# A change to a kernel

A Trainium2 kernel in raw Bass. Each change is traced through the code before it is run; then its result is given, and at the end why.

## The inputs

From the reference program:

~~~python
D_MODEL = 1024
BATCH = 1
SEQ = 256
DEPTH = 2
GRID_W = 64
CTX_LEN = 256
HEAD_DIM = 64
RW_HEADS = 8
RW_DIM = RW_HEADS * HEAD_DIM
LORA_W = 64
LORA_A = 64
LORA_V = 32
LORA_G = 128
ATT_HEADS = 8
KV_HEADS = 2
GROUP = ATT_HEADS // KV_HEADS
ATT_DIM = ATT_HEADS * HEAD_DIM
KV_DIM = KV_HEADS * HEAD_DIM
WINDOW = 128
BLOCK_Q = 128
SPAN = BLOCK_Q + 2 * WINDOW
ATT_SCALE = HEAD_DIM ** -0.5
ROPE_THETA = 10000.0
RW_IN = 3 * RW_DIM + LORA_W + LORA_A + LORA_G
ATT_IN = ATT_DIM + 2 * KV_DIM
N_IN = RW_IN + ATT_IN + 2 * D_MODEL
RW_SPLITS = [RW_DIM, 2 * RW_DIM, 3 * RW_DIM, 3 * RW_DIM + LORA_W, 3 * RW_DIM + LORA_W + LORA_A]
D_FF = 2816
N_EXPERTS = 8
TOP_K = 2
D_FF_EXPERT = 3584
N_DENSE = (DEPTH + 1) // 2
N_MOE = DEPTH // 2
N_VRES = DEPTH - 1
RMS_EPS = 1e-6
GN_EPS = 64e-5
NEG_INF = -1e30
kernel_name = 'hybrid_rwkv7_swa_moe_dit_block'
~~~

The reference program's inputs, by name, type and shape:

~~~text
x: float32 [1, 256, 1024]
c: float32 [1, 1024]
ctx: float32 [1, 256, 1024]
c_ctx: float32 [1024]
norm1: float32 [2, 1024]
norm2: float32 [2, 1024]
w_mod: float32 [2, 1024, 6144]
b_mod: float32 [2, 6144]
w_in: float32 [2, 1024, 4608]
tshift: float32 [2, 2, 1792]
w0: float32 [2, 2, 512]
w_decay_up: float32 [2, 2, 64, 512]
a0: float32 [2, 2, 512]
w_iclr_up: float32 [2, 2, 64, 512]
v0: float32 [1, 512]
w_vres_down: float32 [1, 1024, 32]
w_vres_up: float32 [1, 32, 512]
w_gate_up: float32 [2, 128, 512]
k_k: float32 [2, 512]
k_a: float32 [2, 512]
r_k: float32 [2, 8, 64]
lnx_g: float32 [2, 512]
lnx_b: float32 [2, 512]
q_norm: float32 [2, 64]
k_norm: float32 [2, 64]
sink: float32 [2, 8]
w_br_rwkv: float32 [2, 512, 1024]
w_br_attn: float32 [2, 512, 1024]
w_out: float32 [2, 1024, 1024]
ffn_gate: float32 [1, 1024, 2816]
ffn_up: float32 [1, 1024, 2816]
ffn_down: float32 [1, 2816, 1024]
router: float32 [1, 1024, 8]
moe_gate: float32 [1, 8, 1024, 3584]
moe_up: float32 [1, 8, 1024, 3584]
moe_down: float32 [1, 8, 3584, 1024]
~~~

## The kernel

This version passes the check below. Parts that the changes do not touch are left out, as marked.

~~~python
import numpy as np
import concourse.bass as bass
from concourse import mybir
from contextlib import ExitStack
P = 128
D = 1024
KT = D // P
CTX = LAT = 256
T = CTX + LAT
HD = 64
CH = 64
NCH = CTX // CH
# ... lines 13 to 39 left out
for _name, _w in [("ident", 128), ("strict", 256), ("incl", 256), ("level", 6 * 2 * 128), ("cos", 256), ("sin", 256), ("rot", 128),
                  ("bones", 128), ("bmean", 128), ("mean", 128), ("ones", 128), ("before", 128), ("amask", 512),
# ... lines 42 to 45 left out
def constants():
# ... lines 47 to 54 left out
    put("strict", np.stack([fwd, fwd.T], 1))
    put("incl", np.stack([fwd | (s == t), fwd.T | (s == t)], 1))
    lv = []
    for k in range(6):
        n = 1 << k
        m = (s // (2 * n) == t // (2 * n)) & ((s // n) % 2 == 0) & ((t // n) % 2 == 1)
        lv.append(np.stack([m, m.T], 1))
# ... lines 62 to 68 left out
    put("cos", np.tile(np.cos(ang).T, (2, 1)))
    put("sin", np.tile(np.sin(ang).T, (2, 1)))
# ... lines 71 to 80 left out
    put("mean", np.full((P, P), 1.0 / D))
# ... lines 82 to 93 left out
class Signal:
    def __init__(self, sem, name, book):
        self.sem, self.name, self.book, self.n = sem, name, book, 0
    def done(self, ins, *key):
        ins.then_inc(self.sem, 1)
        self.n += 1
        if key:
            self.book[(self.name,) + key] = self.n
# ... lines 102 to 105 left out
def build(nc, a, out, x_mid, vf_mid, h_mid, book):
# ... lines 107 to 113 left out
    with ctx:
        def sb(name, n, dt=f32):
            return ctx.enter_context(nc.sbuf_tensor(name, [P, n], dt))
# ... lines 117 to 120 left out
        nrm = sb("nrm", 32)
        rstd = sb("rstd", 512)
        csil = sb("csil", KT * 32)
        ctrl = sb("ctrl", 16, i32)
        small = sb("small", 256)
        tidx = sb("tidx", 16, u32)
        sizes = [("hbuf", KT * T), ("work", WORK), ("proj", 14 * T), ("yatt", NB * T), ("mw", 2304)]
        H_AT, W_AT, P_AT, Y_AT = (sum(n_ for _, n_ in sizes[:i]) for i in range(4))
        with ExitStack() as layers:
            hbuf, work, proj, yatt, mw = (layers.enter_context(nc.sbuf_tensor(n_, [P, w_], f32)) for n_, w_ in sizes)
        f32r = mybir.dt.float32r
        def over(*parts):
            made, at = {}, 0
            with ExitStack() as s:
                for name, place, n_ in parts:
                    if place > at:
                        s.enter_context(nc.sbuf_tensor("below_" + name, [P, place - at], f32))
# ... lines 138 to 141 left out
        R = over(("in_w", W_AT + 4096, 4 * BLOCK), ("in_h", W_AT + 10240, 12 * T), ("in_h2", W_AT + 17408, 4 * T), ("in_w2", Y_AT, 2 * BLOCK))
        R.update(over(("mo_h_lo", H_AT, KT * T), ("mo_m_lo", W_AT + 4096, KT * T), ("mo_w2", W_AT + 10240, 2 * BLOCK),
                      ("mo_h_hi", W_AT + 12288, KT * T), ("mo_w", W_AT + 16384, 3 * BLOCK), ("mo_w3", P_AT, BLOCK),
                      *((f"mo_m_hi{i}", P_AT + (3 + 3 * i) * T, 2 * T) for i in range(NB))))
        R.update(over(("gu_h_lo", H_AT, KT * T), ("gu_w2", W_AT + 17408, BLOCK), ("gu_h_hi", P_AT, KT * T),
                      ("gu_w", P_AT + KT * T, 3 * BLOCK), ("gu_w3", Y_AT, 2 * BLOCK)))
        sb("kept", KT * T + MOE_F32)
# ... lines 149 to 151 left out
        bank = [ctx.enter_context(nc.psum_tensor(f"bank{i}", [P, 512], f32)) for i in range(8)]
        def sem(name):
            return ctx.enter_context(nc.semaphore(name))
        pe_done = Signal(sem("pe_done"), "pe", book)
        act_done = Signal(sem("act_done"), "act", book)
        dve_done = Signal(sem("dve_done"), "dve", book)
        pool_done = Signal(sem("pool_done"), "pool", book)
        ring_full = [sem(f"ring_full{i}") for i in range(NS)]
        const_loaded, par_loaded, mw_loaded, x_loaded, c_loaded = (sem(n) for n in
                                                                   ("const_loaded", "par_loaded", "mw_loaded", "x_loaded", "c_loaded"))
        x_stored, vf_stored, vf_loaded, out_stored = (sem(n) for n in ("x_stored", "vf_stored", "vf_loaded", "out_stored"))
        h_stored, h_free, h_loaded = (sem(n) for n in ("h_stored", "h_free", "h_loaded"))
        X = {n: sem("moe_" + n) for n in ("key", "key2", "gat", "xg", "gt", "gtc", "silu", "act", "tr", "trc", "trl", "yc", "xl", "hi", "lo", "wused", "sc", "add", "zero")}
        def C(name, *dims):
            v = co[:, CO[name][0]:CO[name][1]]
            return v if not dims else v.rearrange("p (a b) -> p a b", a=dims[0])
        ident = C("ident")
        strict = C("strict", 2)
        incl = C("incl", 2)
        level = C("level", 12)
        amask = C("amask", 2)
# ... lines 173 to 175 left out
        def wk(off, n, *dims):
            v = work[:, off:off + n]
            if len(dims) == 1:
                return v.rearrange("p (a b) -> p a b", a=dims[0])
            if len(dims) == 2:
                return v.rearrange("p (a b c) -> p a b c", a=dims[0], b=dims[1])
            return v
        h3 = hbuf[:, :].rearrange("p (k t) -> p k t", k=KT)
        pr = proj[:, :].rearrange("p (k t) -> p k t", k=14)
        ya = yatt[:, :].rearrange("p (k t) -> p k t", k=NB)
        x3 = wk(0, 4096, KT)
# ... lines 187 to 226 left out
        def h_parts(stage, l, k):
            c0, nt = cols(l)
            at = slice(T * k, T * k + T)
            if stage == "mg":
                return R["mo_h_hi"][:, T * k:T * k + nt], R["mo_h_lo"][:, T * k + c0:T * k + c0 + nt]
            if stage == "wo":
                return R[f"mo_m_hi{k // 2}"][:, T * (k % 2):T * (k % 2) + nt], R["mo_m_lo"][:, T * k:T * k + nt]
            if stage == "in":
                return R["in_h"][:, at], R["in_h"][:, T * (KT + k):T * (KT + k) + T] if k < 4 else R["in_h2"][:, T * (k - 4):T * (k - 4) + T]
# ... lines 236 to 258 left out
        def mod_beside(place, i):
            if place == "proj":
# ... lines 261 to 267 left out
        soft = lambda u: small[:, 8 * (u % 3):8 * (u % 3) + 8]
# ... lines 269 to 281 left out
        def hb(off, n, *dims):
            v = hbuf[:, off:off + n]
# ... lines 284 to 313 left out
        def cols(l):
            return (0, T) if l == 0 else (CTX, LAT)
# ... lines 316 to 332 left out
        def _(sp):
# ... lines 334 to 361 left out
            sp.dma_start(out, x3[:, :, CTX:T]).then_inc(out_stored, 16)
            sp.wait_ge(out_stored, 16)
        @block.tensor
        def _(pe):
            seen = {}
            def need(sig, *key):
                n = sig.count(*key)
                if seen.get(sig.name, 0) < n:
                    seen[sig.name] = n
                    pe.wait_ge(sig.sem, n)
            def mm(o_, lhsT, rhs, start=True, stop=True, **kw):
                return pe.matmul(o_, lhsT, rhs, start=start, stop=stop, **kw)
# ... lines 374 to 380 left out
            def mod_rows(l, n):
                w = next_item()[:, :].rearrange("p (k c) -> p k c", k=KT)
                cs3 = csil[:, :].rearrange("p (k c) -> p k c", k=KT)
                before = (l, n - 1 if l == 0 and n >= 8 else n - 2)
                if before[1] >= 0:
                    need(dve_done, "modt", *before)
                for k in range(KT):
                    g = k % 4
                    ins = mm(mod_bank(l, n)[32 * g:32 * g + 32, :], cs3[:, k, :], w[:, k, :], start=(k < 4), stop=(k >= 4),
                             tile_position=(0, 32 * g), skip_group_check=True)
                pe_done.done(ins, "modrow", l, n)
                item_done()
            def split_product(o_, stage, l, i):
# ... lines 394 to 400 left out
                    mm(o_, wh[:, k, :], hh, start=(k == 0), stop=False)
                    mm(o_, wl[:, k, :], hh, start=False, stop=False)
                    ins = mm(o_, wh[:, k, :], hl, start=False, stop=(k == KT - 1))
                pe_done.done(ins, "used", stage, l, i)
                if what != "mg" and i % 4 == 3:
                    taken[0] += 1
            def mod_turn(l, n):
                need(act_done, "modrow", l, n)
                for j in range(4):
                    ins = mm(mod_bank(l, n)[:, 2 * j:2 * j + 2], mod_row(n)[:, 128 * j:128 * j + 128], C("sel"))
                pe_done.done(ins, "modt", l, n)
            def mod_step(place, i):
                starts, ends = mod_beside(place, i)
                if ends:
# ... lines 415 to 433 stand in the diff
                        if bi >= 4:
                            need(act_done, "proj", l, bi - 4)
                        else:
                            need(act_done, "rms1", l)
                        split_product(bank[bi % 4][:, :], "in", l, bi)
                        pe_done.mark("proj", l, bi)
                        i = norm_at(bi)
                        if i is not None:
                            need(act_done, "qsq", l, i)
                            if i >= 1:
                                need(act_done, "qrms", l, i - 1)
                            pe_done.done(mm(bank[4][:, :], C("bmean"), wk(3072 + 512 * (i % 2), 512)), "qms", l, i)
                        i = norm_at(bi - 1)
                        if i is not None:
# ... lines 448 to 450 left out
                            pe_done.done(mm(bank[5][:, 0:256], C("rot"), att[:, i, CTX:T]), "qrot", l, i)
                        if l == 0:
                            mod_step("proj", bi)
                for tb in range(4):
                    if tb == 0:
                        need(act_done, "proj", l, 19)
                        need(dve_done, "qrot", l, 4)
                    ins = pe.transpose(bank[4][:, 128 * tb:128 * tb + 128], att[:, 5, 128 * tb:128 * tb + 128], ident)
                pe_done.done(ins, "vtok", l)
# ... lines 460 to 462 left out
                def score(u):
# ... lines 464 to 472 left out
                    pe_done.done(ins, "score", l, u)
                def turn_probs(u):
# ... lines 475 to 480 left out
                    pe_done.done(ins, "pT", l, u)
                def times_values(u):
# ... lines 483 to 490 left out
                    pe_done.done(ins, "pv", l, u)
# ... lines 492 to 500 left out
                if l == 1:
                    pe.wait_ge(mw_loaded, 32)
                    need(act_done, "yatt", 1, NB - 1)
                    for k in range(KT):
                        ins = mm(bank[7][0:32, :], mvd[:, k, :], h3[:, k, :], start=(k == 0), stop=(k == KT - 1))
                    pe_done.done(ins, "vdown")
                    need(act_done, "vdown")
                    for b in range(NB):
                        if b >= 1:
                            need(act_done, "vsig", b - 1)
                        pe_done.done(mm(bank[7][:, :], mvu[0:32, P * b:P * b + P], rstd[0:32, :]), "vup", b)
                pe.wait_ge(mw_loaded, 16 * (l + 1))
                def head(jn, i):
                    _, b, q = jn
                    q0 = 256 * q
                    if i == 1:
                        need(act_done, "kksq", *jn)
                        pe_done.done(mm(bank[6][:, 256:512], C("bones"), j_sq), "kkss", *jn)
                    if i == 2:
# ... lines 520 to 524 left out
                        pe_done.done(ins, "lora", *jn)
                    if i == 4:
                        need(dve_done, "coef", *jn)
                        need(act_done, "sig", *jn)
                        pe_done.done(mm(bank[7][:, 0:256], C("bones"), j_rs), "coef", *jn)
                def post(jn, i):
# ... lines 531 to 533 left out
                    if i == 0:
                        need(act_done, "y", *jn)
                        pe_done.done(mm(bank[7][:, 0:256], C("bmean"), j_Y), "ymean", *jn)
                    if i == 1:
                        need(act_done, "ysq", *jn)
                        pe_done.done(mm(bank[7][:, 256:512], C("bmean"), j_sqp), "yvar", *jn)
                        pe_done.done(mm(bank[6][:, 0:256], mgate[:, P * b:P * b + P], pr[:, 1, 256 * q:256 * q + 256]), "gate", *jn)
# ... lines 541 to 547 left out
                for jn, prev, nxt in layer_jobs(l):
# ... lines 549 to 558 left out
                    for w_, src in enumerate((j_K, j_B)):
                        for s in range(8):
# ... lines 561 to 564 left out
                            if s % 2:
                                pe_done.done(ins, "gram", *jn, w_, s // 2)
                    n = 0
                    for src, m_ in ((j_K, 8), (j_B, 8), (j_v, 4)):
                        for g in range(m_ // 4):
# ... lines 570 to 575 left out
                            pe_done.done(ins, "tok", *jn, n)
                            n += 1
                    for lv in range(6):
                        for d in range(2):
                            need(pool_done, "um", *jn, lv, d)
                            if lv == 0:
                                for c in range(4):
                                    ins = pe.transpose(bank[3 * d][:, 128 * c:128 * c + 128], j_Um[:, 4 * d + c, :], ident)
                                pe_done.done(ins, "x", *jn, lv, d)
# ... lines 585 to 589 left out
                            pe_done.done(ins, "x", *jn, lv, d)
                        if lv == 0:
                            continue
                        for d in range(2):
# ... lines 594 to 601 left out
                            pe_done.done(ins, "mn", *jn, lv, d)
# ... lines 603 to 609 left out
                    for c in range(NCH):
                        for d in range(2):
# ... lines 612 to 619 left out
                            pe_done.done(mm(bank[3 * d][:, 0:128], j_kap[:, s, :], j_S[:, d, :], start=False), "R", *jn, c, d)
# ... lines 621 to 627 left out
                        for d in range(2):
# ... lines 629 to 631 left out
                            pe_done.done(mm(bank[3 * d][:, 128:256], j_N[:, s, :], j_R[:, d, :]), "U", *jn, c, d)
                        for d in range(2):
# ... lines 634 to 637 left out
                            pe_done.done(mm(bank[3 * d][:, 256:384], j_Bt[:, s, :], j_Un[:, d, :], start=False), "state", *jn, c, d)
                            if emit:
                                ins = mm(bank[6][:, 128 * ch:128 * ch + 128], j_Un[:, d, :], j_Qb[:, s, :], start=False,
                                         stop=(c == NCH - 1 and d == 1), skip_group_check=True)
                                pe_done.done(ins, "y", *jn, c, d)
# ... lines 643 to 647 left out
                for n in range(KT):
# ... lines 649 to 655 left out
                    for g in range(2):
# ... lines 657 to 659 left out
                        pe_done.done(ins, "mb", l, n, g)
# ... lines 661 to 671 left out
                for k in range(KT):
# ... lines 673 to 675 left out
                    ins = mm(bank[0][:, 0:nt], C("mean"), wk(12288 + 512 * k, nt), start=(k == 0), stop=(k == KT - 1))
                pe_done.done(ins, "ms2", l)
# ... lines 678 to 680 left out
                if l == 0:
                    need(act_done, "rms2", l)
                    for n in range(11):
# ... lines 684 to 689 left out
                        mod_step("ffn", n)
                    for n in range(KT):
# ... lines 692 to 694 left out
                        if n >= 2:
                            need(dve_done, "res2", n - 2)
                        for k in range(NFF):
                            ins = mm(bank[n % 2][:, :], w[:, k, :], wk(4096 + 512 * k, 512), start=(k == 0), stop=(k == NFF - 1))
                        pe_done.done(ins, "dn", n)
                        item_done()
                        mod_step("ffn", 11 + n)
                else:
                    w = next_item()[:, 0:64].rearrange("p (k e) -> p k e", k=KT)
                    for tb in range(2):
                        for k in range(KT):
                            ins = mm(bank[1][:, 8 * tb:8 * tb + 8], h3[:, k, CTX + P * tb:CTX + P * tb + P], w[:, k, :],
                                     start=(k == 0), stop=(k == KT - 1))
                    pe_done.done(ins, "logits")
                    item_done()
                    for tb in range(2):
                        for g in range(2):
                            for k in range(4):
                                ins = pe.transpose(bank[4 + 2 * tb + g][:, 128 * k:128 * k + 128],
                                                   h3[:, 4 * g + k, CTX + P * tb:CTX + P * tb + P], ident)
                            pe_done.done(ins, "htok", tb, g)
                    need(dve_done, "mask")
                    rmask = rt[:, 0:16].rearrange("p (t e) -> p t e", t=2)
                    mm(bank[0][:, 0:8], C("before"), rmask[:, 0, :]).then_inc(X["wused"], 1)
                    mm(bank[0][:, 8:16], C("before"), rmask[:, 1, :], stop=False).then_inc(X["wused"], 1)
                    mm(bank[0][:, 8:16], C("ones"), rmask[:, 0, :], start=False).then_inc(X["wused"], 1)
                    mm(bank[0][:, 16:24], C("ones"), rmask[:, 0, :], stop=False)
                    pe_done.done(mm(bank[0][:, 16:24], C("ones"), rmask[:, 1, :], start=False), "rank")
# ... lines 723 to 751 left out
                    with pe.Fori(0, jobs_here) as j:
                        pe.wait_ge(X["xl"], j * 2 + 2)
                        def transposes(c):
# ... lines 755 to 757 left out
                            else:
                                pe.wait_ge(X["add"], j * 4 + 1)
# ... lines 760 to 766 left out
                        for kind, c in order:
                            for half in range(2):
                                u = unit(kind, c, half)
                                if kind == "d" and half == 0:
                                    pe.wait_ge(X["trl"], j * EC + (c + 1))
                                    if c == 0:
                                        pe.wait_ge(X["add"], j * 4 + 4)
# ... lines 774 to 801 left out
                            if (kind, c) == ("d", EC - 2):
                                transposes(EC - 1)
                                gather(j + 1, 1)
                    scatter(jobs_here)
        @block.scalar
        def _(act):
            seen = {}
            def need(sig, *key):
                n = sig.count(*key)
                if seen.get(sig.name, 0) < n:
                    seen[sig.name] = n
                    act.wait_ge(sig.sem, n)
            def af(o_, i_, f, *key, **kw):
                act_done.done(act.activation(o_, i_, f, **kw), *key)
# ... lines 816 to 824 stand in the diff
            cs3 = csil[:, :].rearrange("p (k c) -> p k c", k=KT)
            af(cs3[:, :, 0:2], rstd[:, 0:16].rearrange("p (k c) -> p k c", k=KT), ACT.Silu, "csil")
            def mod_rows(l, n):
                need(pe_done, "modrow", l, n)
                if n >= 2:
                    need(pe_done, "modt", l, n - 2)
                af(mod_row(n), mod_bank(l, n)[:, :], ACT.Copy, "modrow", l, n)
            def mod_step(place, i):
                starts, _ = mod_beside(place, i)
                if starts:
                    mod_rows(*starts)
            def high_part(stage, l, i):
                if i >= blocks_of[stage]:
                    return
                j, place, _ = block_item(stage, l, i)
                if place == 0:
                    act.wait_ge(ring_full[j % NS], 16 * (j // NS + 1))
                if i >= DB:
                    need(pe_done, "used", stage, l, i - DB)
                af(block_parts(stage, i)[0], raw_block(stage, l, i), ACT.Copy, "whi", stage, l, i)
            def modulated(stage, l):
                i = 0 if stage == "in" else 1
                for k in range(KT + 1):
                    if k < KT:
                        need(dve_done, "xr", stage, l, k)
                        af(h3[:, k, 0:CTX], h3[:, k, 0:CTX], ACT.Identity, "hctx", stage, l, k,
                           scale=nrm[:, 16 * i + 2 * k + 1:16 * i + 2 * k + 2], bias=modv[:, 24 * i + k, 1:2])
                    if k >= 1:
                        need(act_done, "hctx", stage, l, k - 1)
                        need(dve_done, "hlat", stage, l, k - 1)
                        af(h_parts(stage, l, k - 1)[0], h3[:, k - 1, :], ACT.Copy, "hhi", stage, l, k - 1)
# ... lines 856 to 871 stand in the diff
                        need(dve_done, "qn", l, i - 1)
                    if i < 4:
                        af(rstd[:, :], bank[4][:, :], ACT.Sqrt, "qrms", l, i, scale=float(HD), bias=small[:, 243:244])
                    else:
                        af(rstd[:, :], bank[4][:, :], ACT.Sqrt, "qrms", l, i, bias=small[:, 240:241])
                for bi in range(20):
                    high_part("in", l, bi + 2)
                    need(pe_done, "proj", l, bi)
                    if 2 <= bi < 8:
                        if l == 1 and bi == 2:
                            act.wait_ge(x_stored, 16)
                        src = [4, 5, 0, 1, 2, 3][bi - 2]
                        af(att[:, src, :], bank[bi % 4][:, :], ACT.Copy, "proj", l, bi)
                    else:
# ... lines 886 to 889 left out
                        af(pad[:, :, 1:257], bank[bi % 4][:, :].rearrange("p (a b) -> p a b", a=2), ACT.Copy, "proj", l, bi)
# ... lines 891 to 896 left out
                    if i is not None:
                        if i >= 2:
                            need(pe_done, "qms", l, i - 2)
                        af(wk(3072 + 512 * (i % 2), 512), att[:, i, :], ACT.Square, "qsq", l, i)
# ... lines 901 to 903 left out
                    if l == 0:
                        mod_step("proj", bi)
# ... lines 906 to 908 left out
                for u in range(len(units) + 3):
                    if u < len(units):
# ... lines 911 to 915 left out
                        af(probs(u, nk), score_bank(u)[:, 0:128 * nk], ACT.Exp, bias=soft(u)[:, 1:2], accum_out=soft(u)[:, 2:3])
                        af(soft(u)[:, 3:4], V("sink", b + 4 * hh), ACT.Exp, "exp", l, u, bias=soft(u)[:, 1:2])
# ... lines 918 to 933 left out
                if l == 1:
                    need(pe_done, "vdown")
                    af(rstd[0:32, :], bank[7][0:32, :], ACT.Copy, "vdown")
                    for b in range(NB):
# ... lines 938 to 940 left out
                        af(wk(512 * (b % 2), 512), bank[7][:, :], ACT.Sigmoid, "vsig", b, bias=V("v0", b))
                def head(jn, i):
                    _, b, q = jn
                    if i == 0:
                        need(dve_done, "kkt", *jn)
                        af(j_sq, j_kkt, ACT.Square, "kksq", *jn)
                    if i == 1:
                        need(pe_done, "kkss", *jn)
                        af(j_rs, bank[6][:, 256:512], ACT.Sqrt, "kkrms", *jn, bias=small[:, 241:242])
                    if i == 2:
                        need(pe_done, "lora", *jn)
                        for d in range(2):
                            af(j_lw[:, d, :], bank[7][:, 256 * d:256 * d + 256], ACT.Sigmoid, bias=V("w0", 4 * d + b))
                        for d in range(2):
                            af(j_ic[:, d, :], bank[6][:, 256 * d:256 * d + 256], ACT.Sigmoid, "sig", *jn, bias=V("a0", 4 * d + b))
                    if i == 3:
                        need(dve_done, "cum", *jn)
                        af(jj_P[turn(jn)], j_L, ACT.Exp)
                        af(j_Q, j_L, ACT.Exp, "decay", *jn, scale=-1.0)
# ... lines 960 to 966 left out
                        need(dve_done, "kr", *jn)
                        for h in range(2):
                            af(jj_kap[turn(jn)][64 * h:64 * h + 64, :, 64 * h:64 * h + 64], jj_kr[turn(jn)][64 * h:64 * h + 64, :, 0, :],
                               ACT.Copy, "bd", *jn)
                def post(jn, i):
                    if not emits(jn):
                        return
                    if i == 0:
                        need(dve_done, "yc", *jn)
                        af(j_sqp, j_Y, ACT.Square, "ysq", *jn)
                    if i == 1:
                        need(pe_done, "yvar", *jn)
                        af(j_rsp, bank[7][:, 256:512], ACT.Sqrt, "yrms", *jn, bias=small[:, 242:243])
                first = layer_jobs(l)[0][0]
# ... lines 981 to 987 stand in the diff
                need(pool_done, "zeroed", l)
                for i in range(4):
                    head(first, i)
                for c in range(4):
                    spread(first, c)
                for jn, prev, nxt in layer_jobs(l):
                    b, q = jn[1:]
                    for n in range(5):
                        need(pe_done, "tok", *jn, n)
                        dst = [j_Kt[:, 0:4, :], j_Kt[:, 4:8, :], j_Bt[:, 0:4, :], j_Bt[:, 4:8, :], j_Vt[:, :, :]][n]
                        af(dst, bank[6 + n % 2][:, :].rearrange("p (a b) -> p a b", a=4), ACT.Copy, "tok", *jn, n)
                    for lv in range(1, 6):
                        for d in range(2):
# ... lines 1001 to 1021 left out
                act.dma_start(hbuf[:, :], h_mid).then_inc(h_loaded, 16)
# ... lines 1023 to 1026 left out
                for k in range(KT):
                    af(h_parts("mg", l, k)[0], h3[:, k, c0:c0 + nt], ACT.Copy, "hhi", "mg", l, k)
# ... lines 1029 to 1031 left out
                for n in range(KT):
# ... lines 1033 to 1039 left out
                    if n == 0:
                        act.dma_start(x3, a["x"] if l == 0 else x_mid).then_inc(x_loaded, 16)
# ... lines 1042 to 1044 left out
                for k in range(KT):
                    high_part("mo", l, 18 + k)
                    need(dve_done, "res1", l, k)
                    af(wk(12288 + 512 * k, nt), x3[:, k, c0:c0 + nt], ACT.Square, "sq2", l, k)
                need(pe_done, "ms2", l)
                af(rstd[:, 0:nt], bank[0][:, 0:nt], ACT.Sqrt, "rms2", l, bias=small[:, 240:241])
                if l == 1:
                    need(dve_done, "xr2", l)
                    for k in range(KT):
                        af(h3[:, k, CTX:CTX + 128], h3[:, k, CTX:CTX + 128], ACT.Identity, *(("h2", l) if k == KT - 1 else ()),
                           scale=nrm[:, 16 + 2 * k:17 + 2 * k], bias=modv[:, 24 + k, 0:1])
                if l == 0:
                    for i in range(2):
                        high_part("gu", l, i)
                    modulated("gu", l)
                    act.dma_start(pv[:, :], a["pv"][1]).then_inc(par_loaded, 16)
                    act.dma_start(mw[:, :], a["mw"][1]).then_inc(mw_loaded, 16)
                    for f in range(NFF):
                        high_part("gu", l, 2 * f + 2)
                        need(pe_done, "gu", f, 0)
                        if f >= 2:
                            need(dve_done, "hff", f - 2)
                        af(wk(15360 + 512 * (f % 2), 512), bank[2 * (f % 2)][:, :], ACT.Silu, "silu", f)
                        high_part("gu", l, 2 * f + 3)
# ... lines 1069 to 1076 stand in the diff
                            need(pe_done, "htok", tb, g)
                            af(m_htok[:, tb, 512 * g:512 * g + 512], bank[4 + 2 * tb + g][:, :], ACT.Copy, "htok", tb, g)
                    need(dve_done, "gap")
                    af(small[:, 32:34], small[:, 34:36], ACT.Exp, "gap")
                    need(dve_done, "ctrl")
                    jobs_here = act.value_load(ctrl[0:1, NJ + 1:NJ + 2], min_val=NE, max_val=NJ)
                    def gathered(j, g):
                        act.wait_ge(X["gat"], j * 2 + (g + 1))
                        act.activation(xg_hi[:, 4 * g:4 * g + 4, :], bank[6][:, :].rearrange("p (a b) -> p a b", a=4),
                                       ACT.Copy).then_inc(X["xg"], 1)
                    def outputs(j):
                        act.wait_ge(X["wused"], j * NU + WB)
                        for g in range(2):
                            act.activation(m_y[:, 512 * g:512 * g + 512], [bank[5], bank[7]][g][:, :], ACT.Copy).then_inc(X["yc"], 1)
# ... lines 1091 to 1128 left out
        def _(dve):
            seen = {}
            def need(sig, *key):
                n = sig.count(*key)
                if seen.get(sig.name, 0) < n:
                    seen[sig.name] = n
                    dve.wait_ge(sig.sem, n)
            def dv(ins, *key, hold=True):
                dve_done.done(ins, *key)
                if hold:
                    dve.wait_ge(dve_done.sem, dve_done.n)
# ... lines 1140 to 1142 left out
            dv(dve.memset(csil[:, :], 0.0), "czero")
            for i, e_ in enumerate((EPS, 1e-12, GN_EPS, HD * EPS)):
                dv(dve.memset(small[:, 240 + i:241 + i], e_), "eps")
            dve.wait_ge(const_loaded, 16)
            def mod_turned(l, n):
                need(pe_done, "modt", l, n)
                dve.wait_ge(par_loaded, 16 * (l + 1))
                bm = pv[:, PV["bmod"][0] + 4 * n:PV["bmod"][0] + 4 * n + 4].unsqueeze(2).to_broadcast([P, 4, 2])
                dv(tt(modv_of[l][:, 4 * n:4 * n + 4, :], mod_bank(l, n)[:, 0:8].rearrange("p (m v) -> p m v", v=2), bm, ALU.add), "modt", l, n)
            def mod_step(place, i):
                _, ends = mod_beside(place, i)
                if ends:
                    mod_turned(*ends)
            def norm_scale(i):
                g_ = pv[:, PV[("norm1", "norm2")[i]][0]:][:, 0:KT].unsqueeze(2).to_broadcast([P, KT, 2])
                n3 = nrm[:, 16 * i:16 * i + 16].rearrange("p (k v) -> p k v", v=2)
                dv(tt(n3, modv[:, 24 * i + 8:24 * i + 16, :], g_, ALU.mult))
                dv(tt(n3, n3, g_, ALU.add))
            def low_part(stage, l, i):
                if i >= blocks_of[stage]:
                    return
# ... lines 1164 to 1174 stand in the diff
                        need(act_done, "hhi", stage, l, k - 2)
                        hi, lo = h_parts(stage, l, k - 2)
# ... lines 1177 to 1196 stand in the diff
                    dv(dve.memset(pad[:, :, 257:258], 0.0))
                for m in range(14):
                    if l == 0 and m == 2:
                        mod_step("proj", 4)
                    need(act_done, "proj", l, m if m < 2 else m + 6)
                    pad = wk(8192 + 516 * (m % 2), 516, 2)
                    o_ = pr[:, m, :].rearrange("p (a b) -> p a b", a=2)
                    dv(ts(o_, pad[:, :, 1:257], c0m[:, m:m + 1], None, ALU.mult))
                    dv(stt(o_, pad[:, :, 0:256], V("mu0", m), o_, ALU.mult, ALU.add))
                    dv(stt(o_, pad[:, :, 2:258], V("mu1", m), o_, ALU.mult, ALU.add), "shift", l, m)
                    i = norm_at(m + 6)
                    if i is not None:
                        need(act_done, "qrms", l, i)
                        dv(dve.reciprocal(rstd[:, :], rstd[:, :]))
                        dv(stt(att[:, i, :], att[:, i, :], V("qn") if i < 4 else V("kn"), rstd[:, :], ALU.mult, ALU.mult), "qn", l, i)
                    i = norm_at(m + 5)
                    if i is not None:
                        need(pe_done, "qrot", l, i)
                        t_ = wk(9728, 256)
                        dv(tt(t_, bank[5][:, 0:256], C("sin"), ALU.mult))
                        dv(tt(att[:, i, CTX:T], att[:, i, CTX:T], C("cos"), ALU.mult))
                        dv(tt(att[:, i, CTX:T], att[:, i, CTX:T], t_, ALU.add), "qrot", l, i)
                    if l == 0 and m >= 2:
                        mod_step("proj", m + 6)
                units = attention_units(l)
                for u in range(len(units) + 1):
# ... lines 1223 to 1227 left out
                    if u >= 1:
                        v = u - 1
                        need(act_done, "exp", l, v)
                        dv(tt(soft(v)[:, 4:5], soft(v)[:, 2:3], soft(v)[:, 3:4], ALU.add))
                        dv(dve.reciprocal(soft(v)[:, 5:6], soft(v)[:, 4:5]))
# ... lines 1233 to 1237 left out
                if l == 1:
                    for b in range(NB):
# ... lines 1240 to 1245 left out
                        dv(tt(v_, v_, t_, ALU.add), "vres", b)
# ... lines 1247 to 1255 left out
                def head(jn, i):
# ... lines 1257 to 1261 left out
                    if i == 1:
                        need(act_done, "kkrms", *jn)
                        dv(dve.reciprocal(j_rs, j_rs))
                        dv(tt(j_kk, j_kkt, j_rs, ALU.mult))
                    if i == 2:
                        need(act_done, "sig", *jn)
                        dv(ts(j_lw, j_lw, DECAY, None, ALU.mult))
                        for d in range(2):
                            for c in range(4):
# ... lines 1271 to 1273 left out
                                dv(dve.tensor_tensor_scan(out=o_, data0=i_, data1=i_, initial=0.0, op0=ALU.add, op1=ALU.bypass),
                                   *(("cum",) + jn if (d, c) == (1, 3) else ()), hold=(d, c) == (1, 3))
                    if i == 3:
                        dv(ts(j_kh, j_ic, 1.0, V("ka", b), ALU.subtract, ALU.mult))
                        k2 = k_.unsqueeze(1).to_broadcast([P, 2, 256])
                        dv(stt(j_kh, j_kh, 1.0, k2, ALU.add, ALU.mult))
                        dv(tt(j_rs, j_kh[:, 0, :], j_kh[:, 1, :], ALU.add))
# ... lines 1281 to 1305 left out
                def post(jn, i):
# ... lines 1307 to 1312 left out
                    if i == 2:
                        need(act_done, "yrms", *jn)
                        dv(dve.reciprocal(j_rsp, j_rsp))
                        dv(tt(j_Y, j_Y, j_rsp, ALU.mult))
                        dv(ts(j_Y, j_Y, V("lg", b), V("lb", b), ALU.mult, ALU.add))
                        dv(tt(j_Y, j_Y, jj_cv[turn(jn)], ALU.add))
# ... lines 1319 to 1326 left out
                for jn, prev, nxt in layer_jobs(l):
# ... lines 1328 to 1344 left out
                    for lv in range(6):
                        for d in range(2):
                            N_, M_ = j_N[:, 4 * d:4 * d + 4, :], j_M[:, 4 * d:4 * d + 4, :]
                            if lv == 0:
                                need(pool_done, "um", *jn, lv, d)
                                dv(stt(N_, j_Um[:, 4 * d:4 * d + 4, :], -1.0, idb, ALU.mult, ALU.add), hold=False)
                                need(pe_done, "x", *jn, lv, d)
                                need(pe_done, "tok", *jn, 1)
                                dv(stt(M_, bank[3 * d][:, :].rearrange("p (a b) -> p a b", a=4), -1.0, idb, ALU.mult, ALU.add),
# ... lines 1354 to 1364 left out
                    for c in range(NCH):
# ... lines 1366 to 1368 left out
                        for d in range(2):
# ... lines 1370 to 1372 left out
                            dv(tt(j_S[:, d, :], j_S[:, d, :], bank[3 * d][:, 256:384], ALU.add))
# ... lines 1374 to 1384 left out
                for k in range(KT):
                    need(act_done, "hhi", "mg", l, k)
                    hi, lo = h_parts("mg", l, k)
                    dv(tt(lo, h3[:, k, c0:c0 + nt], hi.bitcast(f32), ALU.subtract), "hlo", "mg", l, k, hold=False)
# ... lines 1389 to 1392 left out
                for n in range(KT):
# ... lines 1394 to 1402 left out
                    dv(tt(m_, m_, s1, ALU.add), "merge", l, n)
# ... lines 1404 to 1406 left out
                dve.wait_ge(x_loaded, 16 * (l + 2))
                spans = [(0, CTX, 1), (CTX, LAT, 0)] if l == 0 else [(CTX, LAT, 0)]
                for n in range(KT):
                    low_part("mo", l, 18 + n)
                    need(pe_done, "wo", l, n)
                    for s0_, n_, v in spans:
                        dv(stt(x3[:, n, s0_:s0_ + n_], bank[n % 2][:, s0_ - c0:s0_ - c0 + n_], modv[:, 16 + n, v:v + 1],
                               x3[:, n, s0_:s0_ + n_], ALU.mult, ALU.add), "res1", l, n, hold=False)
                need(act_done, "rms2", l)
                dv(dve.reciprocal(rstd[:, 0:nt], rstd[:, 0:nt]))
                if l == 1:
                    dv(tt(h3[:, :, c0:c0 + nt], x3[:, :, c0:c0 + nt], rstd[:, 0:nt].unsqueeze(1).to_broadcast([P, KT, nt]), ALU.mult), "xr2", l)
                    for k in range(KT):
                        dv(ts(h3[:, k, CTX + 128:T], h3[:, k, CTX + 128:T], nrm[:, 16 + 2 * k:17 + 2 * k], modv[:, 24 + k, 0:1], ALU.mult, ALU.add),
                           *(("h2", l) if k == KT - 1 else ()), hold=False)
                if l == 0:
                    for i in range(2):
                        low_part("gu", l, i)
                    modulated("gu", l)
                    for f in range(NFF):
# ... lines 1427 to 1431 left out
                        if f % 2:
                            mod_step("ffn", f // 2)
                    for n in range(KT):
                        need(pe_done, "dn", n)
                        for s0_, n_, v in spans:
                            dv(stt(x3[:, n, s0_:s0_ + n_], bank[n % 2][:, s0_:s0_ + n_], modv[:, 40 + n, v:v + 1],
                                   x3[:, n, s0_:s0_ + n_], ALU.mult, ALU.add), "res2", n)
                        mod_step("ffn", 11 + n)
                    dve_done.book[("dve", "ffn", 0)] = dve_done.n
                    continue
                need(pe_done, "logits")
                lg = small[:, 96:112].rearrange("p (t e) -> p t e", t=2)
                top = small[:, 112:128].rearrange("p (t e) -> p t e", t=2)
# ... lines 1445 to 1449 left out
                tf = small[:, 128:144].rearrange("p (t e) -> p t e", t=2)
                dv(dve.tensor_copy(tf, ti))
                dv(tt(small[:, 34:36].unsqueeze(2), top[:, :, 1:2], top[:, :, 0:1], ALU.subtract), "gap")
# ... lines 1453 to 1455 left out
                iota = C("iota")
# ... lines 1457 to 1459 left out
                dv(tt(mask, one1, w8, ALU.add), "mask")
                need(act_done, "gap")
                dv(ts(small[:, 36:38], small[:, 32:34], 1.0, None, ALU.add))
                dv(dve.reciprocal(small[:, 38:40], small[:, 36:38]))
                dv(tt(small[:, 40:42], small[:, 32:34], small[:, 38:40], ALU.mult))
                for tb in range(2):
                    dv(ts(w8[:, tb, :], w8[:, tb, :], small[:, 40 + tb:41 + tb], None, ALU.mult))
                    dv(stt(w8[:, tb, :], one1[:, tb, :], small[:, 38 + tb:39 + tb], w8[:, tb, :], ALU.mult, ALU.add))
# ... lines 1468 to 1474 left out
                dv(tt(keys[:, :, 0:8], keys[:, :, 0:8], one1, ALU.add))
# ... lines 1476 to 1479 left out
                dv(dve.tensor_tensor_scan(out=place, data0=over, data1=over, initial=0.0, op0=ALU.add, op1=ALU.bypass))
                for i in range(3):
# ... lines 1482 to 1485 left out
                    dv(dve.tensor_reduce(rt[:, 144 + i:145 + i], rt[:, 136:144], AX.X, ALU.add))
                    for tb in range(2):
                        dv(stt(rt[:, 136:144], keys[:, tb, 0:8], -128.0, sel, ALU.add, ALU.mult))
                        dv(dve.tensor_reduce(keys[:, tb, 8 + i:9 + i], rt[:, 136:144], AX.X, ALU.add))
                        dv(tt(rt[:, 136:144], w8[:, tb, :], sel, ALU.mult))
                        dv(dve.tensor_reduce(wts[:, tb, 8 + i:9 + i], rt[:, 136:144], AX.X, ALU.add))
# ... lines 1492 to 1494 left out
                dv(ts(rt[0:1, 150:151], place[0:1, 7:8], float(NE), None, ALU.add))
# ... lines 1496 to 1509 left out
                def scattered(j, units_done):
                    for g in range(4):
# ... lines 1512 to 1514 left out
                        for k in range(2):
                            kk_ = 2 * g + k
                            ins = dve.scalar_tensor_tensor(x3[:, kk_, CTX:T], bank[4 + g][:, 256 * k:256 * k + 256], modv[:, 40 + kk_, 0:1],
                                                           x3[:, kk_, CTX:T], ALU.mult, ALU.add)
                        ins.then_inc(X["add"], 1)
# ... lines 1520 to 1554 left out
                dve.wait_ge(X["add"], jobs_here * 4 + 4)
                dv(dve.tensor_copy(small[:, 200:201], small[:, 34:35]), "final")
        @block.gpsimd
        def _(pool):
            seen = {}
            def need(sig, *key):
                n = sig.count(*key)
                if seen.get(sig.name, 0) < n:
                    seen[sig.name] = n
                    pool.wait_ge(sig.sem, n)
            for l in range(L):
                for i in range(20):
                    need(act_done, "whi", "in", l, i)
                    hi, lo = block_parts("in", i)
                    pool_done.done(pool.tensor_tensor(lo, raw_block("in", l, i), hi.bitcast(f32), ALU.subtract), "wlo", "in", l, i)
# ... lines 1570 to 1580 left out
                for v_ in (wk(*J["kapbd"]), hb(1024, 1024), wk(*J["Kbd"]), wk(*J["Bbd"]), wk(*J["vbd"])):
                    pool_done.done(pool.memset(v_, 0.0), "zeroed", l)
                pool.wait_ge(pool_done.sem, pool_done.n)
                def spread(jn):
                    need(dve_done, "bb", *jn)
                    need(act_done, "decay", *jn)
                    for h in range(2):
                        hs = slice(64 * h, 64 * h + 64)
                        s8 = lambda ap: ap.rearrange("p d (c t) -> p (d c) t", c=4)
                        pool_done.done(pool.tensor_tensor(j_B[hs, :, hs], s8(j_bb[hs, :, :]), s8(j_Q[hs, :, :]), ALU.mult), "bd", *jn)
                spread(layer_jobs(l)[0][0])
                for jn, prev, nxt in layer_jobs(l):
                    for lv in range(6):
                        for d in range(2):
# ... lines 1595 to 1600 left out
                            pool_done.done(pool.tensor_tensor(j_Um[:, 4 * d:4 * d + 4, :], j_U[:, 4 * d:4 * d + 4, :],
# ... lines 1602 to 1608 left out
def kernel(**inputs):
# ... lines 1610 to 1615 left out
    for _ in range(2):
# ... lines 1617 to 1620 left out
        x_mid = nc.dram_tensor("x_mid", (P, KT, T), f32, kind="Internal").ap()
        vf_mid = nc.dram_tensor("vf_mid", (P, NB, T), f32, kind="Internal").ap()
        h_mid = nc.dram_tensor("h_mid", (P, KT * T), f32, kind="Internal").ap()
        build(nc, aps, out, x_mid, vf_mid, h_mid, book)
# ... lines 1625 to 1627 left out
def lay_out(i):
# ... lines 1629 to 1638 left out
    o["x"] = c32(x.T.reshape(KT, P, T).transpose(1, 0, 2))
# ... lines 1640 to 1653 left out
    for l in range(L):
# ... lines 1655 to 1666 left out
        put("norm1", i["norm1"][l].reshape(KT, P).T)
        put("norm2", i["norm2"][l].reshape(KT, P).T)
        put("bmod", i["b_mod"][l].reshape(48, P).T)
        for q in range(2):
            put(f"mu{q}", np.stack([i["tshift"][l, q][cs] for cs in rwcols], 1))
        put("w0", i["w0"][l].reshape(8, P).T)
        put("a0", i["a0"][l].reshape(8, P).T)
        for n, s in (("kk", "k_k"), ("ka", "k_a"), ("lg", "lnx_g"), ("lb", "lnx_b")):
            put(n, i[s][l].reshape(NB, P).T)
        put("rk", i["r_k"][l].reshape(NB, P).T)
        if l:
            put("v0", i["v0"][l - 1].reshape(NB, P).T)
# ... lines 1679 to 1710 left out
~~~

## The check

Each version is built for the chip and then run in the instruction-level simulator with its race detector on. The run must end, and the outputs must be finite and agree with the reference within bounds. A version can fail by a data race, a semaphore race, a deadlock, NaN or inf, wrong values, a read of memory that it has not written, or a refusal by the build. The simulator fills memory that was never written with NaN and refuses most reads of bytes that still belong to an earlier tile.

## Change 1, to the kernel above

~~~diff
--- before.py
+++ after.py
@@ -415,19 +415,25 @@
                     mod_turn(*ends)
                 if starts:
                     mod_rows(*starts)
-            pe.wait_ge(const_loaded, 16)
+            def first_norm(l):
+                for k in range(KT):
+                    need(act_done, "sq1", l, k)
+                    ins = mm(bank[2][:, :], C("mean"), proj[:, T * k:T * k + T], start=(k == 0), stop=(k == KT - 1))
+                pe_done.done(ins, "ms1", l)
             for l in range(L):
                 if l == 0:
                     need(act_done, "csil")
-                    for n in range(5):
+                    mod_rows(0, 0)
+                    mod_rows(0, 1)
+                    pe.wait_ge(const_loaded, 16)
+                    mod_turn(0, 0)
+                    first_norm(0)
+                    for n in range(2, 5):
                         if n < 4:
                             mod_rows(0, n)
-                        if n >= 1:
-                            mod_turn(0, n - 1)
-                for k in range(KT):
-                    need(act_done, "sq1", l, k)
-                    ins = mm(bank[0][:, :], C("mean"), wk(4096 + 512 * k, 512), start=(k == 0), stop=(k == KT - 1))
-                pe_done.done(ins, "ms1", l)
+                        mod_turn(0, n - 1)
+                else:
+                    first_norm(1)
                 for n in range(5):
                     for j in range(4):
                         bi = 4 * n + j
@@ -816,9 +822,9 @@
             def own():
                 act.wait_ge(act_done.sem, act_done.n)
             act.dma_start(rstd[:, 0:16], a["c"]).then_inc(c_loaded, 16)
+            act.dma_start(x3, a["x"]).then_inc(x_loaded, 16)
             act.dma_start(co[:, :], a["consts"]).then_inc(const_loaded, 16)
             act.dma_start(pv[:, :], a["pv"][0]).then_inc(par_loaded, 16)
-            act.dma_start(x3, a["x"]).then_inc(x_loaded, 16)
             act.dma_start(mw[:, :], a["mw"][0]).then_inc(mw_loaded, 16)
             need(dve_done, "eps")
             act.wait_ge(c_loaded, 16)
@@ -856,16 +862,24 @@
             for l in range(L):
                 modv = modv_of[l]
                 if l == 0:
-                    for n in range(4):
-                        mod_rows(0, n)
+                    mod_rows(0, 0)
+                    mod_rows(0, 1)
                     act.wait_ge(x_loaded, 16)
                 for k in range(KT):
-                    af(wk(4096 + 512 * k, 512), x3[:, k, :], ACT.Square, "sq1", l, k)
+                    if l:
+                        need(dve_done, "res2", k)
+                    af(proj[:, T * k:T * k + T], x3[:, k, :], ACT.Square, "sq1", l, k)
+                if l:
+                    act.dma_start(x_mid, x3).then_inc(x_stored, 16)
                 need(pe_done, "ms1", l)
-                af(rstd[:, :], bank[0][:, :], ACT.Sqrt, "rms1", l, bias=small[:, 240:241])
+                af(rstd[:, :], bank[2][:, :], ACT.Sqrt, "rms1", l, bias=small[:, 240:241])
+                if l == 0:
+                    mod_rows(0, 2)
+                    mod_rows(0, 3)
                 for i in range(2):
                     high_part("in", l, i)
                 modulated("in", l)
+                act.dma_start(h_mid, hbuf[:, :]).then_inc(h_stored, 16)
                 def q_rms(i):
                     need(pe_done, "qms", l, i)
                     if i >= 1:
@@ -981,7 +995,6 @@
                 need(pe_done, "proj", l, 19)
                 if l == 1:
                     need(pe_done, "vdown")
-                act.dma_start(h_mid, hbuf[:, :]).then_inc(h_stored, 16)
                 act.wait_ge(h_stored, 16 * (l + 1))
                 act.sem_inc(h_free, 1)
                 need(dve_done, "ready", l)
@@ -1069,8 +1082,6 @@
                         if f % 2:
                             mod_step("ffn", f // 2)
                     mod_step("ffn", 11)
-                    need(dve_done, "ffn", 0)
-                    act.dma_start(x_mid, x3).then_inc(x_stored, 16)
                 else:
                     for tb in range(2):
                         for g in range(2):
@@ -1164,11 +1175,14 @@
                 need(act_done, "whi", stage, l, i)
                 hi, lo = block_parts(stage, i)
                 dv(tt(lo, raw_block(stage, l, i), hi.bitcast(f32), ALU.subtract), "wlo", stage, l, i, hold=False)
+            def normed(stage, l, k):
+                dv(tt(h3[:, k, :], x3[:, k, :], rstd[:, :], ALU.mult), "xr", stage, l, k)
             def modulated(stage, l):
                 i = 0 if stage == "in" else 1
                 for k in range(KT + 2):
                     if k < KT:
-                        dv(tt(h3[:, k, :], x3[:, k, :], rstd[:, :], ALU.mult), "xr", stage, l, k)
+                        if (stage, l) != ("in", 0):
+                            normed(stage, l, k)
                         dv(ts(h3[:, k, CTX:T], h3[:, k, CTX:T], nrm[:, 16 * i + 2 * k:16 * i + 2 * k + 1], modv[:, 24 * i + k, 0:1],
                               ALU.mult, ALU.add), "hlat", stage, l, k, hold=False)
                     if k >= 2:
@@ -1177,20 +1191,21 @@
                         dv(tt(lo, h3[:, k - 2, :], hi.bitcast(f32), ALU.subtract), "hlo", stage, l, k - 2, hold=False)
             for l in range(L):
                 modv = modv_of[l]
+                need(act_done, "rms1", l)
+                dv(dve.reciprocal(rstd[:, :], rstd[:, :]))
                 if l == 0:
+                    dve.wait_ge(x_loaded, 16)
+                    for k in range(KT):
+                        normed("in", 0, k)
                     for n in range(4):
                         mod_turned(0, n)
                 norm_scale(0)
+                modulated("in", l)
                 c0m = small[:, 64:78]
                 mu0 = pv[:, PV["mu0"][0]:PV["mu0"][1]]
                 mu1 = pv[:, PV["mu1"][0]:PV["mu1"][1]]
                 dv(tt(c0m, mu0, mu1, ALU.add))
                 dv(ts(c0m, c0m, -1.0, 1.0, ALU.mult, ALU.add))
-                need(act_done, "rms1", l)
-                dv(dve.reciprocal(rstd[:, :], rstd[:, :]))
-                if l == 0:
-                    dve.wait_ge(x_loaded, 16)
-                modulated("in", l)
                 for i in range(2):
                     pad = wk(8192 + 516 * i, 516, 2)
                     dv(dve.memset(pad[:, :, 0:1], 0.0), hold=False)
~~~

### Trace

1. Hunks in diff order.
- PE start: the `const_loaded` wait moves after `mod_rows(0, 1)`; `first_norm` writes `bank[2]` instead of `bank[0]` and reads `proj[:, T*k:T*k+T]` instead of `wk(4096 + 512*k)`; at l=0 it sits between `mod_turn(0, 0)` and the remaining mod steps.
- ACT DMAs: the load of `x3` is issued before `consts` and `pv`.
- ACT layer start: only `mod_rows(0, 0)` and `(0, 1)` precede the squares; `mod_rows(0, 2)`, `(0, 3)` follow `rms1`; at l=1 `sq1` waits on `res2` per k; the `x_mid` store moves here; `rms1` reads `bank[2]`; the `h_mid` store moves up to just after `modulated`.
- ACT later: the old `h_mid` store and the old `x_mid` store with `need(dve_done, "ffn", 0)` are removed.
- DVE: `normed` is split out and skipped inside `modulated` for ("in", 0); the `rms1` wait and reciprocal move first; at l=0 the eight `normed` run before `mod_turned(0, 0..3)` and `norm_scale(0)`; the `c0m` work moves after `modulated`.

2. PE start, l=0. Do `mod_rows(0, 0)` and `(0, 1)` need constants? They read `csil` and ring items, with `need(act_done, "csil")` in front. `C("sel")` and `C("mean")` are first used after `pe.wait_ge(const_loaded, 16)`. Nothing is read early.

3. Is there a cycle at the start?
- PE: rows 0, rows 1, turn 0 (needs ACT modrow 0), `first_norm` (needs `sq1`), then `mod_rows(0, 2)`, which needs DVE modt(0,0).
- ACT: modrow 0, modrow 1, eight squares, wait `ms1`, `rms1`, modrow 2, modrow 3.
- DVE: wait `rms1`, reciprocal, eight `normed`, modt 0 to 3.
- modt(0,0) needs PE turn 0, already issued before `first_norm`. For n=2, 3, 4 PE does rows 2/turn 1, rows 3/turn 2, turn 3. Each wait points backwards, so no cycle exists.

4. Bank 2 and proj as new places. At l=0 the next writer of `bank[2]` is `split_product` for bi=2, which is behind `need(act_done, "rms1", l)`, the reader. At l=1 DVE may still read banks 0 and 1 for `res2` 6 and 7, and the new bank is neither. The squares take proj columns 0..4095, which overlay `gu_h_hi` (8*512 = 4096); `gu_w` starts beyond at P_AT+4096. `res2` k follows PE `dn` k, and matmuls complete in program order, so gu reads are finished. `mod_bank` is left out, so its distance from bank 2 cannot be confirmed.

5. Moved DMAs. Does the `x_mid` store at l=1 see finished data? The last square is behind `need(dve_done, "res2", 7)`, which covers every write of x3, replacing the removed "ffn" wait. The printed `act.wait_ge(x_stored, 16)` at bi == 2 still guards that reuse. The `h_mid` store follows the k = KT trip, which needs `hctx` 7 and `hlat` 7, so hbuf is complete; `h_stored` is still awaited at 16*(l+1) before `h_free`.

6. DVE order at l=0: what did "xr" stand for?
- Formerly DVE ran `mod_turned(0, 0..3)`, `norm_scale(0)`, then `modulated`, whose first act for k was the "xr" increment. An ACT wait on "xr" therefore also covered every earlier write of `nrm` and `modv`, since a count on `dve_done` includes all increments before it.
- Now `for k in range(KT): normed("in", 0, k)` increments all eight "xr" counts before `mod_turned(0, 0)` and before `norm_scale(0)`.
- The reader in ACT `modulated`, printed whole: `need(dve_done, "xr", stage, l, k)` and then `af(h3[:, k, 0:CTX], ..., scale=nrm[:, 16*i+2*k+1:...], bias=modv[:, 24*i+k, 1:2])`.

7. Does another wait in ACT cover `nrm`? Trace ACT after `rms1`.
- `mod_rows(0, 2)` waits for PE modrow 2 and PE modt 0. `mod_rows(0, 3)` waits for PE modrow 3 and PE modt 1.
- PE modrow 3 itself needed DVE modt(0,1), so ACT is transitively behind DVE modt 0 and 1. That covers `modv` 0..7, the bias operands.
- `norm_scale(0)` reads `modv[:, 8:16]`, filled by modt 2 and 3. DVE modt 3 needs PE turn 3, which needs ACT modrow 3. So `nrm[:, 0:16]` can only be written after ACT modrow 3 finishes.
- Between ACT modrow 3 and `hctx` stand only `high_part("in", 0, 0)` and `(…, 1)`. They wait at most on `ring_full`; the "used" wait applies only for i >= DB. The feeding SP lines are left out, but a ring slot is freed by the consumers of its weights, not by `norm_scale`, which carries no key.

8. Run the first trips. k=0: "xr" 0 is long satisfied; ACT reads `nrm[:, 1:2]`. k=1: "xr" 1 is satisfied; ACT reads `nrm[:, 3:4]`; only then comes `need(dve_done, "hlat", stage, l, 0)`, the first wait behind `norm_scale`. From k=2 on the reads are ordered. At l=0 nothing wrote `nrm` earlier, so trips 0 and 1 read scales that DVE may be writing or has not yet written. The Trainium skill's architecture page states that engines run in parallel and synchronize only through semaphores, so nothing else orders them.

9. Would timing hide it? The two `high_part` copies probably take longer than one turn, one modt and two small `nrm` operations, so the values may even come out right. The missing edge remains on every schedule. If ACT arrived first, the bytes would be unwritten.

10. Remaining: at l=1 `normed` runs inside `modulated` after `norm_scale(0)`, so "xr" keeps its old meaning there. `c0m` is still computed before the shift loop on DVE.

11. Weighing: the certain fault is the unordered pair, DVE `norm_scale(0)` writing `nrm` against ACT `hctx` k=0 and k=1 reading it at l=0. A read of unwritten bytes is only a schedule-dependent form of it. The expected failure is a data race on `nrm`.

Verdict before the run: it fails with a data race (chance of passing: 5 in 100).

### Result

The version failed with a data race.

~~~text
RaceCondition: Single-core race (core 0)
WRITE(nrm) without proper synchronization with prior op READ(nrm) which is Activation instruction #22, but this WRITE is only synchronized with Activation instructions through #19.
Prior Instruction I-10843 : ACT Activation wait:S[dve_done]>=7 out=[dt.float32@hbuf_set:[[4096, 128], [1, 256]]] in=[dt.float32@hbuf_set:[[4096, 128], [1, 256]], dt.float32@modt_set+1:[[192, 128], [1, 1]], dt.float32@nrm_set+1:[[32, 128], [1, 1]], 0] func=ActivationFunctionType.Identity  update:S[act_done]++1
Current Instruction I-13310 : DVE TensorTensor wait:S[dve_done]>=18 out=[dt.float32@nrm_set:[[32, 128], [1, 16]]] in=[dt.float32@modt_set+16:[[192, 128], [1, 16]], dt.float32@pv_set:[[142, 128], [1, 8], [0, 2]]] op=AluOpType.mult  update:S[dve_done]++1
~~~

## Trying a fix

Steps 6 to 8 found it. I-10843 is ACT `hctx` at k=0, reading `nrm_set+1` after only `dve_done` >= 7; I-13310 is the first DVE write in `norm_scale(0)`, behind `dve_done` >= 18. ACT needs a count on `norm_scale` before the loop, because "xr" no longer implies it.

~~~diff
--- before.py
+++ after.py
@@ -851,4 +851,6 @@
             def modulated(stage, l):
                 i = 0 if stage == "in" else 1
+                if stage == "in":
+                    need(dve_done, "scale", l, i)
                 for k in range(KT + 1):
                     if k < KT:
@@ -1169,5 +1171,5 @@
                 n3 = nrm[:, 16 * i:16 * i + 16].rearrange("p (k v) -> p k v", v=2)
                 dv(tt(n3, modv[:, 24 * i + 8:24 * i + 16, :], g_, ALU.mult))
-                dv(tt(n3, n3, g_, ALU.add))
+                dv(tt(n3, n3, g_, ALU.add), "scale", l, i)
             def low_part(stage, l, i):
                 if i >= blocks_of[stage]:
~~~

The keyed last operation of `norm_scale(0)` follows all four `mod_turned` calls and is itself the second of the two `nrm` writes, so one wait orders every `hctx` read of stage "in" at l=0. No cycle arises: DVE reaches it after ACT modrow 3, which ACT issues earlier. No extra increment shifts a count. The remaining risk is a second race around `bank[2]`, `proj` or the moved stores, which the first race hid; the printed waits appear to cover them. Chance of passing: 85 in 100.

The patched version passed the check.

The pass confirms that one keyed wait removes the reported race and that no other fault shows in this version; it was not run on a chip. It cures the fault and keeps the hoisted `normed` calls. It gives up only the early start of `hctx` 0 and 1 at l=0, which was the fault; at l=1 "xr" 0 already implies the wait. No run tested the moved stores or `bank[2]` alone.

## Why change 1 failed

The deciding rule is the Trainium skill's, in its architecture overview: engines run in parallel and synchronize only through semaphores. Before the change, "xr" 0 was incremented after `norm_scale(0)`, so its count covered `nrm`; after it, that increment came thirteen before the one of the second `nrm` write. A chip could therefore use unwritten or half-made scales for `hctx` 0 and 1; not run there.

The trace in hindsight. Steps 6 to 8 decided it, naming the pair and the trips k=0 and k=1; the message shows the k=0 read and bears out the modrow 3 bound, and the k=1 read follows from the code. Step 9's "values may even come out right" stays open; the message lists the read as the prior operation, so likely ACT got there first. Step 7's remark on who frees a ring slot rested on left-out SP lines, and step 4 left `mod_bank` open; the patched version keeps both as they were, and the simulator raised nothing there.

To carry over. When signalled operations are hoisted above other writes on one engine's counting semaphore, list every buffer that waiters on that key read, here `nrm` as well as `h3`, and check that each write still precedes the increment they wait for or is ordered before the read by another wait, as the `modv` writes are here.
